# A change to a kernel

A Trainium2 kernel in raw Bass. Each change is traced through the code before it is run; then its result is given, and at the end why.

## The inputs

From the reference program:

~~~python
D_MODEL = 2048
BATCH = 1
SEQ = 256
DEPTH = 1
EPS = 1e-6
NSA_HEAD_DIM = 128
NSA_HEADS = D_MODEL // 256
NSA_KV_GROUPS = 2
NSA_HPG = NSA_HEADS // NSA_KV_GROUPS
NSA_WIDTH = NSA_HEADS * NSA_HEAD_DIM
NSA_KV_WIDTH = NSA_KV_GROUPS * NSA_HEAD_DIM
CMP_BLOCK = 32
CMP_STRIDE = 16
SLC_BLOCK = 64
SLC_TOPK = 16
WINDOW = 512
Q_BLOCK = 128
SEL_BIG = 1e6
RWKV_HEAD_DIM = 64
RWKV_HEADS = D_MODEL // 128
RWKV_WIDTH = RWKV_HEADS * RWKV_HEAD_DIM
W_RANK = 64
A_RANK = 64
G_RANK = 160
LNX_EPS = 64e-5
NSA_COLS = NSA_WIDTH + 6 * NSA_KV_WIDTH + 3 * NSA_HEADS
RWKV_COLS = 3 * RWKV_WIDTH + W_RANK + A_RANK + G_RANK
IN_COLS = NSA_COLS + RWKV_COLS
MIX_WIDTH = NSA_WIDTH + RWKV_WIDTH
MEM_TOKENS = 256
MEM_HEADS = 4
MEM_HEAD_DIM = D_MODEL // MEM_HEADS
N_GROUPS = 4
EXPERTS_PER_GROUP = 8
N_EXPERTS = N_GROUPS * EXPERTS_PER_GROUP
TOP_K_INNER = 2
EXPERT_FF = 256
kernel_name = "hymba_nsa_rwkv7_hiermoe_layer"
~~~

The reference program's inputs, by name, type and shape:

~~~text
x: float32 [1, 256, 2048]
mem: float32 [1, 256, 2048]
ln1_g: float32 [1, 2048]
w_in: float32 [1, 2048, 5944]
cmp_pos_k: float32 [1, 32, 128]
cmp_w1_k: float32 [1, 4096, 128]
cmp_w2_k: float32 [1, 128, 128]
cmp_pos_v: float32 [1, 32, 128]
cmp_w1_v: float32 [1, 4096, 128]
cmp_w2_v: float32 [1, 128, 128]
nsa_norm_g: float32 [1, 1024]
rwkv_mu: float32 [1, 3360]
rwkv_w0: float32 [1, 1024]
rwkv_w_up: float32 [1, 64, 1024]
rwkv_a0: float32 [1, 1024]
rwkv_a_up: float32 [1, 64, 1024]
rwkv_g_up: float32 [1, 160, 1024]
rwkv_k_k: float32 [1, 1024]
rwkv_k_a: float32 [1, 1024]
rwkv_r_k: float32 [1, 16, 64]
rwkv_lnx_g: float32 [1, 1024]
rwkv_lnx_b: float32 [1, 1024]
w_out: float32 [1, 2048, 2048]
ln_mem_g: float32 [1, 2048]
ln2_g: float32 [1, 2048]
wq_mem: float32 [1, 2048, 2048]
wk_mem: float32 [1, 2048, 2048]
wv_mem: float32 [1, 2048, 2048]
wo_mem: float32 [1, 2048, 2048]
ln3_g: float32 [1, 2048]
router_group_w: float32 [1, 2048, 4]
router_group_b: float32 [1, 4]
router_expert_w: float32 [1, 2048, 32]
router_expert_b: float32 [1, 32]
moe_w_gate: float32 [1, 32, 2048, 256]
moe_w_up: float32 [1, 32, 2048, 256]
moe_w_down: float32 [1, 32, 256, 2048]
lnf_g: float32 [2048]
~~~

## The kernel

This version passes the check below. Parts that the changes do not touch are left out, as marked.

~~~python
from contextlib import ExitStack
import concourse.bass as bass
from concourse import mybir
F32 = mybir.dt.float32
F32R = mybir.dt.float32r
I32 = mybir.dt.int32
ALU = mybir.AluOpType
ACT = mybir.ActivationFunctionType
AX = mybir.AxisListType
P = 128
T, D = 256, 2048
NT = T // P
NC = D // P
# ... lines 14 to 25 left out
RW = 1024
# ... lines 27 to 32 left out
UC = 256
# ... lines 34 to 38 left out
class Progress:
    def __init__(self, sem, steps):
        self.sem, self.steps, self.n = sem, list(steps), 0
        self.value = {k: i + 1 for i, k in enumerate(self.steps)}
# ... lines 43 to 49 left out
def decoder_layer(nc, x_in, mem, ln1_g, w_in, cmp_pos_k, cmp_w1_k, cmp_w2_k, cmp_pos_v, cmp_w1_v,
# ... lines 51 to 55 left out
    with ctx:
        def sem(name):
            return ctx.enter_context(nc.semaphore(name))
# ... lines 59 to 63 left out
        def over(name, at, *dims, dtype=F32R):
            return nc.alloc_sbuf_tensor_at(name, [P, *dims], dtype, offset=arena_base + 4 * at)
# ... lines 66 to 83 left out
        UN = NC * UC
        fixed = Region(0, FIXED)
        ring = fixed.take(RING, UN)
        hT_at = fixed.at
        hT = fixed.take(NC, T)
        concat_at = fixed.at
# ... lines 90 to 103 left out
        x_slot = over("tokens", start, NT, D, dtype=F32)
# ... lines 105 to 127 left out
        first_square_junk = over("first_square_junk", -(-r1.at // 8) * 8, NT, D, dtype=mybir.dt.bfloat16)
# ... lines 129 to 144 left out
        blk = over("compress_blocks", piece_at[-1], 2, CMP, 32, dtype=F32)
        r1.at = piece_at[4] + 2 * PW
# ... lines 147 to 149 left out
        zer = over("zeros", r1.at, P)[:, :]
        r1.take(P)
        diag_at = r1.at
        dg = over("norm_diagonals", diag_at, NT, P, dtype=F32)
# ... lines 154 to 171 left out
        w1_home = (kmT.rearrange("p c t -> p (c t)"), over("compress_v_weights", sm_at, UN, dtype=F32)[:, :])
# ... lines 173 to 177 left out
        hid_hi = (over("hidden_hi_low_chunks", concat_at, 8, T), over("hidden_hi_high_chunks", HI, 8, T))
        hid_lo = over("hidden_lo_chunks", hT_at, NC, T)
        pieces = [over(f"piece{i}", at, 2, PW) for i, at in enumerate(piece_at)]
        mem_square_junk = over("mem_square_junk", sm_at + UN, D, dtype=mybir.dt.bfloat16)[:, :]
        r3 = Region(keep2, ARENA)
        rwkv_hi = over("rwkv_outputs_hi", start, NC // 2, T)
        square_junk = over("square_junk", start + NC // 2 * T, NT, D, dtype=mybir.dt.bfloat16)
# ... lines 185 to 192 left out
        qmT = over("memory_queries", start, NC, T, dtype=F32)
# ... lines 194 to 196 left out
        units_at = (keep2 - UN, 0, UN, 2 * UN, 3 * UN, concat_at, ARENA - UN, hT_at)
        expert_unit = [over(f"expert_unit{i}", at, UN, dtype=F32)[:, :] for i, at in enumerate(units_at)]
        h3 = over("h3_by_chunk", start, NC, 2, NT, P)
        hs = over("entries_by_expert", start, NC, 2 * T, dtype=F32)
        r5 = Region(x_end, ARENA - UN)
        lnp, rb = r5.take(NC), r5.take(36)
        hs_pair = over("pair_entries", -(-r5.at // 8) * 8, NC, P, dtype=F32)
        rw, iota_e, not_before = r5.take(NC, 36), r5.take(2 * T), r5.take(P)
        ones, minus, lgT = r5.take(P), r5.take(P), r5.take(T)
        by_tile, upto, lg = r5.take(2, NE), r5.take(2, NE), r5.take(2, 36)
        rtmp, both_sums = r5.take(2, NE), r5.take(36)
        first_entry, last_entry, entry_sum = r5.take(2), r5.take(2), r5.take(2)
        r5.take(-(-(x_end + NC + 36) // 8) * 8 + NC * P - r5.at)
        r5.at = -(-r5.at // 8) * 8
        def take_over(name, *dims):
            v = over(name, r5.at, *dims)
            r5.take(*dims)
            return v
        late_square_junk = over("late_square_junk", entries_end, 2, NT, 512, dtype=mybir.dt.bfloat16)
        osp = [take_over(f"down_hi_lo_{i}", 2, 512) for i in range(2)]
        hid = r5.take(FF)
        thm = r5.take(FF)
        tTs = over("hidden_turned", entries_end + 2 * NT * P, 2, 2, P, dtype=F32)
        G = over("slot_onehots", r5.at, NT, 4 * CAP, dtype=F32)
        r5.take(NT, 4 * CAP)
        Gt = over("scatter_onehots", entries_end, 2, NT, P)
        G_all = over("entry_onehots", entries_end, NT, 2 * T)
        slot_weight, half_factor, factor2 = r5.take(2), r5.take(2), r5.take(2)
        round_weights, round_pos = r5.take(NT, 3), r5.take(NT, 2)
        assert r3.at <= ARENA - 2 * UN
        def gate_up_unit(i):
            return expert_unit[i].rearrange("p (g c n) -> p g c n", g=2, n=FF)
        def down_unit(i):
            return expert_unit[i].rearrange("p (c n) -> p c n", n=D)
        def unit_of(p, kind, e):
            if p >= NPAIR - 2 and kind == 2 or p == NPAIR - 1 and kind == 1:
                return 6 * NPAIR - (6 if kind == 1 else 4 if p < NPAIR - 1 else 2) + e
            if kind == 2:
                return 6 * p + 6 + e
            return 6 * p - (2 if p else 0) + (4 if p and kind else 2 * kind) + e
# ... lines 237 to 243 stand in the diff
        iota_r = r5.take(CAP)
        entry, late_entry = r5.take(2, NE), r5.take(2, NE)
        edge, base = r5.take(NE), r5.take(NE)
        gd_, ge, geq, goh = (r5.take(2, NGR) for _ in range(4))
        rmax, rtop, pg, m2, e2, w1_, w2_ = (r5.take(2) for _ in range(7))
        d8, eq8, o1, o2, c8 = (r5.take(2, EPG) for _ in range(5))
        comb = r5.take(2, NPAIR, 3)
        routed, posm = r5.take(2, NE), r5.take(2, NE)
        wtie = r5.take(EPG)
        osum = r5.take(2)
        ioti = small_i[:, 0:P]
        base_i = small_i[:, P // 2:P // 2 + NE]
        count_i = ctx.enter_context(nc.sbuf_tensor("visit_counts", [P, 4], I32))
        def slot(s):
            return ring[:, s, :]
        def unit_kc(s):
            return slot(s).rearrange("p (c n) -> p c n", n=UC)
        c_ln1, c_lnm, c_ln2, c_nsa, c_w0, c_a0, c_kk, c_ka, c_rk, c_lg, c_lb = (
            0, 16, 32, 48, 56, 64, 72, 80, 88, 96, 104)
        c_ln3 = 112
        c_mu, c_posk, c_posv = 128, 156, 188
        def col(i):
            return prm[:, i:i + 1]
        bank = [ctx.enter_context(nc.psum_tensor(f"bank{i}", [P, 512], F32)) for i in range(8)]
        def b2(i, n=2):
            return bank[i][:, :].rearrange("p (a b) -> p a b", a=n)
        win = w_in[0].rearrange("(c p) n -> p c n", p=P)
        R0 = NSA_COLS
        units = []
        def wcols(w, c0):
            return w[:, :, c0:c0 + UC]
        units.append(("misc", win, R0 + 3 * RW))
        units.append(("misc2", win, None))
        def rkv(g):
            for j in range(3):
                units.append((("rkv", g, j), win, R0 + j * RW + g * UC))
# ... lines 280 to 295 left out
        for w, i in mem_units:
            units.append(((w, i), wkm if w == "mk" else wvm, i * UC))
# ... lines 298 to 302 left out
        index = {k: n for n, k in enumerate(keys)}
        LOOPS = (("wout", w_out[0]), ("wq", wq_mem[0]), ("wo", wo_mem[0]))
        NLU = D // UC
# ... lines 306 to 356 left out
            k for g in range(NGRP) for k in
            [("X0", g, 0), ("AM", g, 1, 0), ("X0", g, 1), ("AM", g, 1, 1)]
            + [("AM", g, lv) for lv in LV if lv > 1]])
        SUMMED = {"na": 16, "n2": 24, "n3": 32, "nf": 40}
        squared = sem("act_squared")
        NORMS = ("n1", "nm", "na", "n2", "n3")
        fills = {k: (4 if k == "na" else 8) for k in NORMS}
        act_n = Progress(sem("act_norm"), [k for n in NORMS + ("nf",) for k in ([("n1", q, tt) for tt in range(NT) for q in ("sq", "sqrt")]
                                               if n == "n1" else ([] if n in SUMMED else [(n, "sq")]) + [(n, "sqrt")])])
        dve_n = Progress(sem("dve_norm"), [k for n in NORMS for k in
                                           ([("n3", "out", 0), ("n3", "out", 1), ("n3", "var"), ("n3", "out", 2),
                                             ("n3", "out", 3), ("n3", "factor")] + [("n3", "out", f) for f in range(4, 8)]
                                            if n == "n3" else
                                            [(n, "var"), (n, "factor" if n == "n2" else "diag")] * (n != "n1")
                                            + [("n1", k, tt) for tt in range(NT) for k in ("var", "diag")] * (n == "n1")
                                            + [(n, "out", f) for f in range(fills[n]) if n == "n1"])]
                         + [("nf", "var")] + [("nf", "out", f) for f in range(8)])
        act_h1 = Progress(sem("tokens_hi"), range(8))
        act_mh = Progress(sem("mem_hi"), range(8))
        dve_ml = Progress(sem("mem_lo"), range(8))
        pe_n = Progress(sem("pe_norm"), [(n, f) for n in NORMS for f in range(fills[n])])
        HT = [(h, tt) for h in range(NH) for tt in range(NT)]
        NHT = len(HT)
        pe_a = Progress(sem("pe_nsa"), ["h", "sum", "kv"] + [
            k for i in range(NHT + 2) for k in
            ([("s", i)] if i < NHT else []) + ([("t", i - 1)] if 0 < i <= NHT else [])
            + ([("o", i - 2)] if i > 1 else [])])
        dve_a = Progress(sem("dve_nsa"), ["cube", "gelu", "kcmp"] + [
            k for i in range(NHT) for k in (("m", i), ("p", i))])
        act_a = Progress(sem("act_nsa"), ["hcw", "hc", "th"] + [
            k for i in range(NHT + 2) for k in
            ([("e", i)] if i < NHT else []) + ([("t", i - 1)] if 0 < i <= NHT else [])
            + ([("o", i - 2)] if i > 1 else [])])
        pool_a = Progress(sem("pool_nsa"), ["blk"])
        pe_loop = sem("pe_loop")
        loop_full = [sem(f"loop_raw_full{i}") for i in range(2)]
# ... lines 393 to 398 stand in the diff
        def loop_source(wv_, n, i, s):
            if n == 1:
                return wv_[:, :, bass.ds((2 * i + s) * UC, UC)]
            k = NC // 2 * (s ^ (n == 0))
            return wv_[:, k:k + NC // 2, bass.ds((2 * i) * UC, WC)]
        def loop_slot(n, s):
            return unit_kc(s) if n == 1 else slot(s).rearrange("p (c n) -> p c n", n=WC)
        MEM_ORDER = [("s", 0), ("s", 1), ("t", 0), ("s", 2), ("o", 0), ("t", 1), ("s", 3), ("o", 1),
                     ("t", 2), ("t", 3), ("o", 2), ("o", 3)]
        pe_m = Progress(sem("pe_mem"), [k for w, h in MEM_ORDER
                                        for k in ([(w, h, 0), (w, h, 1)] if w == "s" else [(w, h)])])
        dve_m = Progress(sem("dve_mem"), [k for h in range(MH) for k in
                                          [("m", h, 0), ("m", h, 1), ("p", h, 0), ("p", h, 1)]])
        act_m = Progress(sem("act_mem"), [k for w, h in MEM_ORDER
                                          for k in ([("e", h, 0), ("e", h, 1)] if w == "s" else [(w, h)])])
        def score_bank(h, tt):
            return bank[2 - 2 * (h % 2) + tt]
        def turned_bank(h):
            return bank[4 + 3 * (h % 2)]
        def output_banks(h):
            return (2, 3) if h % 2 else (5, 6)
        pe_r = Progress(sem("pe_router"), ["flat", "logits", "pos", "cnt"])
        dve_r = Progress(sem("dve_router"), ["h3lo", "flat", "gd", "goh", "m2", "routed", "all", "base", "posm", "ovi", "weights"])
        act_r = Progress(sem("act_router"), [("h3hi", i) for i in range(NLU // 2)] + ["flat", "ge", "e2"])
        unit_full = [sem(f"expert_unit{i}_full") for i in range(NSLOT)]
        pe_gu, pe_dq = sem("moe_gate_up_half"), sem("moe_down_quarter")
        last_down = [[sem(f"last_down{k}_quarter{q}_full") for q in range(4)] for k in range(2)]
        onehot_g = sem("moe_slot_onehot")
        pe_hs, act_hs, dve_hs = sem("moe_gathered"), sem("moe_gathered_odd"), sem("moe_gathered_even")
        act_pair, dve_pair, pool_pair = sem("moe_first_pair_odd"), sem("moe_first_pair_even"), sem("moe_pair_copied")
        pe_gt, dve_gt = sem("moe_slots_known"), sem("moe_slots_copied")
        act_th, dve_h1, dve_hid = sem("moe_tanh"), sem("moe_hidden_1"), sem("moe_hidden")
        pe_trh, act_tT = sem("moe_hidden_transposed"), sem("moe_hidden_copied")
        act_os, dve_os = sem("moe_down_hi"), sem("moe_down_lo")
        pe_sc, dve_sc = sem("moe_scattered"), sem("moe_added")
        over_full, over_done = sem("round_weights_full"), sem("round_pair_done")
# ... lines 435 to 439 left out
        SRC_NA, SRC_N2, SRC_MEM = 1, 5, 13
# ... lines 441 to 468 left out
        def piece_half(p, part):
# ... lines 470 to 472 left out
            return piece_buffer(p)[:, part, :].rearrange("p (c n) -> p c n", n=UC if keys[n][0] in TOKMAJOR else P)
# ... lines 474 to 495 left out
        def _(sp):
            def load(n):
                key, src, c0 = units[n]
                if n >= 2:
                    sp.wait_ge(piece_lo, 4 * (n - 2) + 4)
                if key == "misc2":
                    sp.dma_start(raw_unit(n)[:, :, 32:56], win[:, :, 2560:2584]).then_inc(s_gates, 16)
                    src, dst = win[:, :, R0 + 3 * RW + 256:R0 + 3 * RW + 288], raw_unit(n)[:, :, 0:32]
                else:
                    src, dst = wcols(src, c0), raw_unit(n)
                sp.dma_start(dst, src).then_inc(raw_full[n % 2], 16)
# ... lines 507 to 512 left out
            for w, r, n in rows:
                src = (rwkv_r_k[0].rearrange("(a b) d -> a (b d)", b=2) if w is None
                       else w[0].rearrange("(a b) -> a b", b=P))
                sp.dma_start(tA[r:r + n, 0, 0:P], src).then_inc(s_prm, 16)
# ... lines 517 to 543 left out
            for i, (w) in enumerate((cmp_w1_k, cmp_w1_v)):
                sp.dma_start(w1_home[i].rearrange("p (l f) -> p l f", l=CMP),
                             w[0].rearrange("(l d) f -> d l f", d=HD)).then_inc(s_w1[i], 16)
            for i, w in enumerate((cmp_w2_k, cmp_w2_v)):
# ... lines 548 to 550 left out
            def load_unit(expert, kind, i, full):
                if kind < 2:
                    for gu, src in enumerate((moe_w_gate, moe_w_up)):
                        w = src[0, bass.ds(expert, 1)].rearrange("e (p c) n -> p (e c) n", p=P)
                        sp.dma_start(gate_up_unit(i)[:, gu], w[:, kind * (NC // 2):kind * (NC // 2) + NC // 2, :])\
                            .then_inc(full, 16)
                else:
                    w = moe_w_down[0, bass.ds(expert, 1)].rearrange("e (c p) n -> p (e c) n", p=P)
# ... lines 559 to 563 left out
            for n, (_, w) in enumerate(LOOPS):
# ... lines 565 to 651 left out
        def _(pe):
            PASSES = ((0, 0), (0, 1), (1, 0))
            def hidden_x(part, c):
                return hid_lo[:, c] if part else hid_hi[c // 8][:, c % 8]
            def product(k):
# ... lines 657 to 668 left out
                if key == "misc2":
# ... lines 670 to 672 left out
                    for t, (x_, w_) in enumerate(PASSES):
                        mm = pe.matmul(b[0:56, 0:T], w(w_)[:, c % 4, :], hidden_x(x_, c),
# ... lines 675 to 678 left out
                if key[0] in TOKMAJOR:
                    if r == 0:
                        pe.matmul(b2(n % 2, 4), zer, bc(zer.unsqueeze(1), 4, P), start=True, stop=False)
                    half = k % 8 // 4
                    c = 4 * (p % 4) + k % 4
                    for x_, w_ in PASSES:
                        mm = pe.matmul(b[:, half * UC:half * UC + UC], hidden_x(x_, c)[:, half * P:half * P + P],
                                       w(w_)[:, k % 4, :], start=False, stop=r == 2 * NC - 1 and x_ == 1)
                else:
                    half, c = divmod(r, NC)
                    for t, (x_, w_) in enumerate(PASSES):
                        mm = pe.matmul(b[:, half * T:half * T + T], w(w_)[:, k % 8, :], hidden_x(x_, c),
# ... lines 691 to 699 left out
            def norm_transpose(name, f, src, by, free, place=part):
# ... lines 701 to 703 left out
                for j in range(4):
                    c = 4 * c4 + j
                    mm = pe.matmul(bank[4 + f % 4][:, j * P:j * P + P], src[:, tt, c * P:c * P + P], by[:, tt, :],
                                   start=True, stop=True)
                mm.then_inc(*pe_n.mark((name, f)))
            def token_transpose(name, f, added, free):
                tt, c4 = part(f)
                pe.wait_ge(out_loop, added + f + 3)
# ... lines 712 to 735 left out
            def head_sums(b, src):
                for pi in range(2):
                    for tt in range(NT):
                        at = 2 * (NT * pi + tt)
                        mm = pe.matmul(bank[b][:, at:at + 2], src[:, pi, tt * P:tt * P + P], heads2, start=True, stop=True)
                return mm
            def head_spread(b, src):
                for pi in range(2):
                    for tt in range(NT):
                        o = slice(tt * P, tt * P + P)
                        mm = pe.transpose(b2(b)[:, pi, o], src[:, pi, o], ident)
                return mm
            for g in range(NGRP):
# ... lines 749 to 774 left out
                for tt in range(NT):
                    for k, c, pi in pairs(tt):
                        for r in HEADS:
                            pe.matmul(b2(2 + 2 * tt, 4)[r, k, :].rearrange("p (a b) -> p a b", a=2),
# ... lines 779 to 785 left out
                for tt in range(NT):
                    for k, c, pi in pairs(tt):
                        for r in HEADS:
                            mm = pe.matmul(b2(3 + 3 * tt, 4)[r, k, :].rearrange("p (a b) -> p a b", a=2),
# ... lines 790 to 792 left out
                for lv in LV:
# ... lines 794 to 799 left out
                    for k in range(8):
                        for r in HEADS:
                            mm = pe.matmul(b2(2, 8)[r, k, :], AM[r, k // 4, k % 4, :], X[r, 0, k // 4, k % 4, :],
# ... lines 803 to 808 left out
                    if lv < 5:
                        for k in range(8):
                            for r in HEADS:
                                mm = pe.matmul(b2(5, 8)[r, k, :], X[r, 1, k // 4, k % 4, :], Ps[r, k // 4, k % 4, :],
                                               start=True, stop=True)
                        mm.then_inc(*pe_rw.mark(("X", g, lv, 0)))
                    for k in range(8):
                        for r in HEADS:
                            mm = pe.matmul(b2(7, 8)[r, k, :], Ps[r, k // 4, k % 4, :], X[r, 1, k // 4, k % 4, :],
# ... lines 818 to 988 left out
                if 0 < i <= NHT:
                    nsa_transposes(i - 1)
                    gap2()
                if i > 1:
                    nsa_values(i - 2)
                    gap2()
            gap2()
            pe.wait_ge(*dve_n.at(("na", "diag")))
            for f in range(4):
                norm_transpose("na", f, ya, dg, None)
            pe.wait_ge(*act_proj.at(keys[-1]))
            pe.nop().then_inc(out_loop, 2)
            def looped_tokens(n, src, src_ready, turn=0):
                for q in range(PAIRS):
                    pe.wait_ge(out_loop, n * NLU + max(2, 2 * q))
                    for s in range(2):
                        for h in range(2):
                            pe.wait_ge(loop_lo, 4 * q + 2 * (NLU * n + s) + h + 1)
                            pe.wait_ge(src_lo, src_ready[s])
                            for half in range(2):
                                b = bank[2 * (q % 2) + half][:, :]
                                for c in range(NC // 4):
                                    cc = NC // 2 * (s ^ turn) + NC // 4 * h + c
                                    for k, (x_, y_) in enumerate(PASSES):
                                        end = s + h == 2 and c == NC // 4 - 1 and k == 2
                                        mm = pe.matmul(b, src(x_, cc)[:, half * P:half * P + P],
                                                       lspl[2 * s + h][:, y_, c * WC:c * WC + WC],
                                                       start=s + h + c + k == 0, stop=end)
                                if s + h == 2 and half == 0:
                                    mm.then_inc(pe_first, 1)
                        mm.then_inc(pe_loop, 1)
            def looped_turned(n, src, src_ready):
                with pe.Fori(0, NLU // 2) as i:
                    for s in range(2):
                        pe.wait_ge(out_loop, n * NLU + s + 1 + 2 * i)
                        for h in range(2):
# ... lines 1025 to 1036 stand in the diff
                    return over_concat[:, c, :]
                return over_hT[:, c, :] if c < NC // 2 else rwkv_hi[:, c - NC // 2, :]
            def normed(x_, c):
                return (over_concat, over_hT)[x_][:, c, :]
# ... lines 1041 to 1047 stand in the diff
                for tt in range(NT):
                    if h >= 2:
                        pe.wait_ge(*act_m.at(("e", h - 2, tt)))
                    for j in range(4):
                        mm = pe.matmul(score_bank(h, tt)[:, 0:T], qmT[:, 4 * h + j, tt * P:tt * P + P],
                                       kmT[:, 4 * h + j, :], start=j == 0, stop=j == 3)
                    mm.then_inc(*pe_m.mark(("s", h, tt)))
            def memory_transposes(h):
                pe.wait_ge(*dve_m.at(("p", h, 1)))
                if h >= 2:
                    pe.wait_ge(*act_m.at(("t", h - 2)))
                for mt in range(2):
                    for tt in range(NT):
                        mm = pe.transpose(turned_bank(h)[:, mt * T + tt * P:mt * T + tt * P + P],
                                          mp[:, h % 2, tt, mt * P:mt * P + P], ident)
                mm.then_inc(*pe_m.mark(("t", h)))
            def memory_values(h):
                pe.wait_ge(*act_m.at(("t", h)))
                if h == 1:
                    for tt in range(NT):
                        pe.wait_ge(*act_m.at(("e", 2, tt)))
                elif h >= 2:
                    pe.wait_ge(src_lo, SRC_MEM + h - 1)
                for j in range(4):
                    for mt in range(2):
                        mm = pe.matmul(bank[output_banks(h)[j // 2]][:, (j % 2) * T:(j % 2) * T + T],
                                       vm[:, mt, (4 * h + j) * P:(4 * h + j) * P + P], mpT[:, h % 2, mt, :],
                                       start=mt == 0, stop=mt == 1)
                mm.then_inc(*pe_m.mark(("o", h)))
            for what, h in MEM_ORDER:
                if what == "s":
                    memory_scores(h)
                elif what == "t":
                    memory_transposes(h)
                else:
                    memory_values(h)
            looped_tokens(2, normed, (SRC_MEM + MH // 2, SRC_MEM + MH))
# ... lines 1085 to 1116 left out
            for src, at in ((routed, 0), (upto, 64)):
                for tt in range(NT):
                    mm = pe.matmul(bank[0][:, at:at + NE], ones, src[:, tt, :], start=tt == 0, stop=tt == 1)
# ... lines 1120 to 1152 left out
            def gate_up(p, q):
                half = q // 2
                def place(e):
                    return unit_of(p, half, e) % NSLOT
                if q % 2 == 0:
                    for e in range(2):
                        pe.wait_ge(unit_full[place(e)], 32 * (unit_of(p, half, e) // NSLOT + 1))
# ... lines 1160 to 1162 left out
                elif q % 2 == 0:
                    pe.wait_ge(pool_pair, 2 * p + half - 1)
# ... lines 1165 to 1209 left out
            def scattered(b, f, q, turn):
                for half in range(2):
                    mm = pe.matmul(bank[b][:, :], Gt[:, turn, f % 2, :], osp[q % 2][:, half, :],
                                   start=half == 0, stop=half == 1)
# ... lines 1214 to 1292 left out
        def _(act):
# ... lines 1294 to 1298 left out
            def sumsq(name, src, n, junk):
                for tt in range(NT):
                    ins = A(junk, src[:, tt, 0:n], ACT.Square, accum_out=rms_s[:, tt:tt + 1])
# ... lines 1302 to 1305 left out
            def copy_out(n):
# ... lines 1307 to 1309 left out
                if key == "misc":
                    ins = nc.scalar.copy(zraw[:, 0:2, 1:T + 1], b2(i))
# ... lines 1312 to 1314 left out
                elif key[0] == "rkv":
                    act.wait_ge(*(dve_rw.at(("mix", key[1] - 1)) if key[1] else dve_c.at("mixm")))
                    ins = nc.scalar.copy(zraw[:, 2 * key[2]:2 * key[2] + 2, 1:T + 1], b2(i))
                else:
# ... lines 1319 to 1321 left out
                    elif key[0] == "mv":
                        dst = vm[:, :, j * UC:j * UC + UC]
# ... lines 1324 to 1327 left out
                    ins = nc.scalar.copy(dst, b2(i))
# ... lines 1329 to 1383 left out
            for g in range(NGRP):
# ... lines 1385 to 1389 left out
                for pi in range(2):
                    cw, ca = 2 * g + pi, 8 + 2 * g + pi
                    A(tA[:, pi, :], b2(2)[:, pi, :], ACT.Tanh, bias=prm2[:, cw:cw + 1], scale=0.5)
                    ins = A(tB[:, pi, :], b2(3)[:, pi, :], ACT.Tanh, bias=prm2[:, ca:ca + 1], scale=0.5)
# ... lines 1394 to 1475 left out
            for i in range(NHT + 2):
# ... lines 1477 to 1492 left out
                if 0 < i <= NHT:
# ... lines 1494 to 1497 left out
                        act.wait_ge(*pe_a.at(("o", i - 3)))
                    t_ = pT[:, (i - 1) % 2]
                    nc.scalar.copy(flat(t_[:, 0:4]).rearrange("p (a b) -> p a b", a=2)[:, :, 0:nk], b2(5)[:, :, 0:nk])
                    nc.scalar.copy(t_[0:NCMP, 4, :], bank[6][0:NCMP, 0:P]).then_inc(*act_a.mark(("t", i - 1)))
                    if i == NHT:
                        rwkv_outputs_hi(1).then_inc(src_hi, 1)
                    gap2()
                if i > 1:
                    h, tt = HT[i - 2]
                    act.wait_ge(*pe_a.at(("o", i - 2)))
                    nc.scalar.copy(ya[:, tt, h * P:h * P + P], bank[7][:, 0:P]).then_inc(*act_a.mark(("o", i - 2)))
                    act.wait_ge(*act_a.at(("o", i - 2)))
                    if i > 2:
                        act.wait_ge(squared, i - 2)
                    A(junk, ya[:, tt, h * P:h * P + P], ACT.Square, accum_out=rms_p[:, tt, h:h + 1])\
                        .then_inc(squared, 1)
                    gap2()
            def loop_half(s, h):
                nc.scalar.copy(lspl[2 * s + h][:, 0, :], slot(s)[:, h * HU:h * HU + HU]).then_inc(loop_hi, 1)
            def loop_weights(at, s):
                act.wait_ge(loop_full[s], 8 * at + 16)
                for h in range(2):
                    loop_half(s, h)
            def squares(i, n):
                for tt in range(NT):
                    act.wait_ge(out_loop, n * NLU + tt + 3 + 2 * i)
                    if n and i >= 2:
                        act.wait_ge(squared, SUMMED["n2"] + NT * (i - 2) + tt + 1)
                    A(late_square_junk[:, i % 2, tt, :] if n else square_junk[:, tt, bass.ds(i * WC, WC)], x[:, tt, bass.ds(i * WC, WC)], ACT.Square,
                      accum_out=rms_p[:, tt, bass.ds(i, 1)]).then_inc(squared, 1)
            def loop_stream(n, out_copy=False, last=False, square_last=True):
                def step(i, s, weights):
                    if out_copy or weights:
                        act.wait_ge(pe_loop, 2 * i + n * NLU + s + 1)
                    if out_copy:
# ... lines 1533 to 1539 stand in the diff
                        squares(i, n)
                if last:
                    for i in range(PAIRS):
                        for s in range(2):
                            step(i, s, i < PAIRS - 1)
                        if i < PAIRS - 1:
                            tokens_hi(i)
                    return
                with act.Fori(0, NLU // 2 - 1) as i:
                    for s in range(2):
                        step(i, s, True)
                step(NLU // 2 - 1, 0, not last)
                step(NLU // 2 - 1, 1, False)
            def tokens_hi(i):
                for tt in range(NT):
                    ins = A(h3_part(0, tt, i), x_part(tt, i), ACT.Copy)
                ins.then_inc(*act_r.mark(("h3hi", i)))
            act.wait_ge(loop_full[0], 16)
            act.wait_ge(piece_read, PIECES - 2)
            loop_half(0, 0)
            root("na")
            gap2()
            for f in range(4):
                normed_hi("na", f, c_nsa, lambda c: over_hT[:, c, :]).then_inc(src_hi, 1)
            loop_half(0, 1)
            loop_weights(0, 1)
            loop_stream(0, square_last=False)
            for f in range(8):
                normed_hi("n2", f, c_ln2, lambda c: over_concat[:, c, :]).then_inc(src_hi, 1)
                if f == 5:
                    squares(NLU // 2 - 1, 0)
            loop_weights(NLU, 1)
            root("n2")
            loop_stream(1, out_copy=True)
            act.wait_ge(*dve_n.at(("n2", "factor")))
            for what, h in MEM_ORDER:
# ... lines 1576 to 1587 left out
                else:
                    act.wait_ge(*pe_m.at(("o", h)))
                    for j in range(2):
                        ins = nc.scalar.copy(over_concat[:, 4 * h + 2 * j:4 * h + 2 * j + 2, :], b2(output_banks(h)[j]))
# ... lines 1592 to 1609 left out
            def gathered(q, first):
# ... lines 1611 to 1615 left out
                for e in range(2):
                    ins = nc.scalar.copy(hs_pair[:, o, e * CAP:e * CAP + CAP], hs[:, o, bass.ds(first[e], CAP)])
# ... lines 1618 to 1620 left out
            def hidden(b):
                return nc.scalar.copy(tTs[:, b, :, :], b2(b, 4)[:, 0:2, :])
# ... lines 1623 to 1688 left out
        def _(dve):
# ... lines 1690 to 1709 left out
            def normed_out(name, f, gcol):
                tt, c4 = part(f)
                dve.wait_ge(*pe_n.at((name, f)))
                g_ = prm[:, gcol + 4 * c4:gcol + 4 * c4 + 4].unsqueeze(2)
                V.tensor_tensor(hT[:, 4 * c4:4 * c4 + 4, tt * P:tt * P + P], b2(4 + f % 4, 4), bc(g_, 4, P), ALU.mult)\
# ... lines 1715 to 1776 left out
            V.tensor_scalar(gates, b2(3, 16)[:, 0:2, 0:24], 0.5, 0.5, ALU.mult, ALU.add).then_inc(*dve_c.mark("gates"))
            dve.wait_ge(*pool_c.at("masks"))
            for g in range(NGRP):
# ... lines 1780 to 1797 left out
                V.tensor_copy(by_head(tI), bc(small_k.unsqueeze(2), 8, CH)).then_inc(*dve_rw.mark(("kn", g)))
# ... lines 1799 to 1811 left out
                V.tensor_tensor(tF, tF, b2(5), ALU.mult)
# ... lines 1813 to 1831 left out
                V.tensor_tensor(tI, b2(6), zv, ALU.mult).then_inc(*dve_rw.mark(("tI", g)))
                m2_ = bc(flat(M2).unsqueeze(1), 4, P)
                def masked(dst, b):
                    return V.tensor_tensor(dst.rearrange("p a b c -> p a (b c)"), b2(b, 4), m2_, ALU.mult)
                for tt in range(NT):
                    dve.wait_ge(*pe_rw.at(("G", g, tt)))
                    masked(AB[:, tt], 2 + 2 * tt)
                    link(V.tensor_tensor(X[:, 0, tt], b2(5 + 2 * tt, 8)[:, 0:4, :], bc(M0.unsqueeze(1), 4, CH), ALU.mult))
                    V.tensor_tensor(X[:, 0, tt], X[:, 0, tt], bc(id64.unsqueeze(1), 4, CH), ALU.add)\
# ... lines 1841 to 1885 left out
                V.tensor_copy(by_head(tC), bc(small_v.unsqueeze(2), 8, CH)).then_inc(*dve_rw.mark(("vn", g)))
                dve.wait_ge(*pe_rw.at(("vb", g)))
                link(V.tensor_tensor(tB, tB, b2(4), ALU.mult))
# ... lines 1889 to 1893 left out
                V.tensor_tensor(concatT[:, 8 + 2 * g:10 + 2 * g, :], tB, b2(5), ALU.mult)\
# ... lines 1895 to 1927 left out
            for i in range(NHT + 2):
                if i < NHT:
# ... lines 1930 to 1936 left out
                    V.tensor_tensor(s2, b2(2 + i % 2)[:, :, 0:nk], bc(biasw[:, tt, 0:nk].unsqueeze(1), 2, nk), ALU.add)
# ... lines 1938 to 1955 left out
                    V.tensor_tensor(p2, p2, bc(c_[:, 1:3].unsqueeze(2), 2, nk), ALU.mult)\
                        .then_inc(*dve_a.mark(("p", i)))
                if 0 < i <= NHT:
                    gap2()
                    if i == NHT:
                        dve.wait_ge(src_hi, 1)
                        V.tensor_tensor(over_concat[:, NC // 2:, :], concatT[:, NC // 2:, :], rwkv_hi[:, :, :].bitcast(F32),
                                        ALU.subtract).then_inc(src_lo, 1)
                if i > 1:
                    gap2()
            gap2()
            for p in range(issued2[0], PIECES):
                piece_rest(p)
            def loop_half(at, s, h):
                dve.wait_ge(loop_hi, 2 * at + 2 * s + h + 1)
                sl, r = lspl[2 * s + h], h * HU
                V.tensor_tensor(sl[:, 1, :], slot(s)[:, r:r + HU], sl[:, 0, :].bitcast(F32), ALU.subtract)\
                    .then_inc(loop_lo, 1)
            def loop_weights(at, s):
                for h in range(2):
                    loop_half(at, s, h)
            everything = slice(None)
            diagonals("na", NH * HD)
            loop_half(0, 0, 0)
            for f in range(4):
                dve.wait_ge(src_hi, SRC_NA + f + 1)
                normed_lo(f, c_nsa, lambda c: over_concat[:, c, :], lambda c: over_hT[:, c, :]).then_inc(src_lo, 1)
            loop_half(0, 0, 1)
            loop_weights(0, 1)
            def tokens_lo(i):
                dve.wait_ge(*act_r.at(("h3hi", i)))
                for tt in range(NT):
                    ins = V.tensor_tensor(h3_part(1, tt, i), x_part(tt, i), h3_part(0, tt, i).bitcast(F32), ALU.subtract)
                return ins
            def loop_stream(n, residual=True, last=False):
                def step(i, s, weights):
                    if residual and s == 1:
                        for tt in range(NT):
                            if tt == 0:
                                dve.wait_ge(pe_first, i + PAIRS * (n // 2) + 1)
                            else:
# ... lines 1997 to 2002 stand in the diff
                    for i in range(PAIRS):
                        for s in range(2):
                            if last and s and i:
                                tokens_lo(i - 1)
                            step(i, s, i < PAIRS - 1 or (s == 0 and not last))
                    return
                with dve.Fori(0, NLU // 2 - 1) as i:
                    for s in range(2):
                        step(i, s, True)
                step(NLU // 2 - 1, 0, not last)
                step(NLU // 2 - 1, 1, False)
            dve.wait_ge(s_x, 16)
            loop_stream(0)
            for f in range(8):
                dve.wait_ge(src_hi, SRC_N2 + f + 1)
                normed_lo(f, c_ln2, lambda c: over_hT[:, c, :], lambda c: over_concat[:, c, :]).then_inc(src_lo, 1)
            rms_var("n2", D)
            loop_weights(NLU, 1)
            link(rms_factor("n2"))
            V.tensor_scalar(query_minus, rms_r, -MHD ** -0.5, None, ALU.mult)
            V.tensor_scalar(query_factor, rms_r, MHD ** -0.5, None, ALU.mult).then_inc(*dve_n.mark(("n2", "factor")))
            dve.wait_ge(*dve_n.at(("n2", "factor")))
            loop_stream(1, residual=False)
            def output_lo(h):
                dve.wait_ge(*act_m.at(("o", h)))
                for j in range(2):
                    o = (everything, slice(4 * h + 2 * j, 4 * h + 2 * j + 2), everything)
                    ins = V.tensor_tensor(over_hT[o], b2(output_banks(h)[j]), over_concat[o].bitcast(F32), ALU.subtract)
                ins.then_inc(src_lo, 1)
            for h in range(MH):
                st = mst[:, h % 2]
                for tt in range(NT):
                    dve.wait_ge(*pe_m.at(("s", h, tt)))
                    if h >= 2:
                        dve.wait_ge(*act_m.at(("e", h - 2, tt)))
# ... lines 2038 to 2068 left out
            def first_only(dst, eq, w):
                n = w.shape[-1]
                link(TT(dst, eq, bc(w.unsqueeze(1), 2, n), ALU.mult))
                link(V.tensor_reduce(rtop, dst, AX.X, ALU.max))
                link(TT(dst, dst, bc(rtop.unsqueeze(2), 2, n), ALU.is_equal))
# ... lines 2074 to 2078 left out
            TT(gd_, lg[:, :, 0:NGR], bc(rmax.unsqueeze(2), 2, NGR), ALU.subtract).then_inc(*dve_r.mark("gd"))
            dve.wait_ge(*dve_r.at("gd"))
            link(V.tensor_scalar(geq, gd_, 0.0, None, ALU.is_equal))
            link(TT(goh, geq, bc(wtie[:, 0:NGR].unsqueeze(1), 2, NGR), ALU.mult))
            link(V.tensor_reduce(rtop, goh, AX.X, ALU.max))
            TT(goh, goh, bc(rtop.unsqueeze(2), 2, NGR), ALU.is_equal).then_inc(*dve_r.mark("goh"))
# ... lines 2085 to 2087 left out
            link(TT(tmp, lge, bc(goh.unsqueeze(2), 2, EPG, NGR), ALU.mult))
            link(V.tensor_reduce(d8, tmp, AX.X, ALU.add))
            link(V.tensor_reduce(rmax, d8, AX.X, ALU.max))
            link(TT(d8, d8, bc(rmax.unsqueeze(2), 2, EPG), ALU.subtract))
# ... lines 2092 to 2096 left out
            link(TT(eq8, d8, bc(m2.unsqueeze(2), 2, EPG), ALU.is_equal))
            first_only(o2, eq8, wtie)
            link(TT(eq8, o1, o2, ALU.add))
            for t in range(NT):
                ins = TT(routed[:, t].rearrange("p (g j) -> p g j", g=NGR), bc(goh[:, t].unsqueeze(2), NGR, EPG),
                         bc(eq8[:, t].unsqueeze(1), NGR, EPG), ALU.mult)
# ... lines 2103 to 2120 left out
            def slot_numbers():
                link(TT(late_entry, entry, bc(edge.unsqueeze(1), 2, NE), ALU.is_gt))
                link(TT(posm, entry, bc(base.unsqueeze(1), 2, NE), ALU.subtract))
# ... lines 2124 to 2133 left out
            def expert_weights():
# ... lines 2135 to 2145 left out
                link(TT(c8, o1, bc(w1_.unsqueeze(2), 2, EPG), ALU.mult))
                link(TT(eq8, o2, bc(w2_.unsqueeze(2), 2, EPG), ALU.mult))
                link(TT(c8, c8, eq8, ALU.add))
                V.tensor_copy(comb[:, :, :, 0], bc(rms_r.unsqueeze(2), 2, NPAIR))
                for t in range(NT):
                    for e in range(2):
                        ins = TT(comb[:, t, :, 1 + e].rearrange("p (g j) -> p g j", g=NGR), bc(goh[:, t].unsqueeze(2), NGR, EPG // 2),
                                 bc(c8[:, t].rearrange("p (j e) -> p e j", e=2)[:, e].unsqueeze(1), NGR, EPG // 2), ALU.mult)
                ins.then_inc(*dve_r.mark("weights"))
            def pair_copied(o, first):
                for e in range(2):
                    ins = V.tensor_copy(hs_pair[:, o, e * CAP:e * CAP + CAP], hs[:, o, bass.ds(first[e], CAP)])
# ... lines 2158 to 2227 left out
            with dve.If(nov > 0):
                dve.wait_ge(squared, SUMMED["nf"] - 4)
                V.tensor_copy(osum[:, 0:1], osum[:, 1:2]).then_inc(over_done, 1)
                with dve.Fori(0, ROUNDS - 1) as r:
# ... lines 2232 to 2236 left out
                    TT(late_entry, entry, bc(edge.unsqueeze(1), 2, NE), ALU.is_gt).then_inc(over_base, 1)
                    dve.wait_ge(over_base, r * 5 + 3)
                    TT(posm, entry, bc(base.unsqueeze(1), 2, NE), ALU.subtract).then_inc(over_base, 1)
                    dve.wait_ge(over_base, r * 5 + 4)
                    TT(posm, posm, late_entry, ALU.mult).then_inc(over_base, 1)
                    with dve.Fori(0, NPAIR) as j:
# ... lines 2243 to 2245 left out
                        V.tensor_copy(round_weights, comb[:, :, bass.ds(j, 1), :].rearrange("p t o c -> p t (o c)"))
                        V.tensor_copy(round_pos, posm[:, :, bass.ds(j * 2, 2)]).then_inc(over_g, 1)
                        dve.wait_ge(over_g, v * 2 + 1)
                        for tt in range(NT):
                            ins = TT(G[:, tt, 0:P].rearrange("p (e s) -> p e s", s=CAP), bc(iota_r.unsqueeze(1), 2, CAP),
                                     bc(round_pos[:, tt, :].unsqueeze(2), 2, CAP), ALU.is_equal)
                        ins.then_inc(over_g, 1)
                        pair_copied(slice(0, NC), [dve.value_load(base_i[0:1, bass.ds(j * 2 + e, 1)], min_val=0,
# ... lines 2254 to 2278 left out
        def _(pool):
# ... lines 2280 to 2292 left out
            for k, B in enumerate((2, 4, 8, 16, 32, 64)):
# ... lines 2294 to 2325 left out
            for g in range(NGRP):
                def level(lv, t0, t1):
                    n = 4 * (t1 - t0)
                    a = AB[:, t0:t1].rearrange("p a b c d -> p (a b) c d")[:, :, 0, :]
                    return G_.tensor_tensor(AM[:, t0:t1].rearrange("p a b c -> p (a b) c"), a,
                                            bc(MTk[:, lv, :].unsqueeze(1), n, CH), ALU.mult)
                for tt in range(NT):
                    pool.wait_ge(*dve_rw.at(("G", g, tt)))
                    link(G_.tensor_tensor(X[:, 1, tt], AB[:, tt, :, 0, :], bc(MTk[:, 0, :].unsqueeze(1), 4, CH), ALU.mult))
                    G_.tensor_tensor(X[:, 1, tt], X[:, 1, tt], bc(id64.unsqueeze(1), 4, CH), ALU.add)\
# ... lines 2336 to 2342 left out
            for i in range(2):
                G_.memset(blk[:, i, :, 2 * NCMP:], 0.0)
                for n in range(NG):
                    kv = kvc[:, 2 * i + n, :].rearrange("p (m r) -> p m r", r=STRIDE)
                    for lh in range(2):
                        o = blk[:, i, lh * 16:lh * 16 + 16, n * NCMP:n * NCMP + NCMP].rearrange("p l c -> p c l")
                        c0 = (c_posk, c_posv)[i] + lh * 16
                        ins = G_.tensor_tensor(o, kv[:, lh:lh + NCMP, :],
                                               bc(prm[:, c0:c0 + 16].unsqueeze(1), NCMP, 16), ALU.add)
# ... lines 2352 to 2377 left out
            def copied_pair(p):
                first = [pool.value_load(base_i[0:1, 2 * p + e:2 * p + e + 1], min_val=0, max_val=2 * T - CAP)
                         for e in range(2)]
                for half in range(2):
                    pool.wait_ge(pe_gu, 2 * p + half - 1)
                    o = slice(NC // 2 * half, NC // 2 * half + NC // 2)
                    for e in range(2):
                        ins = G_.tensor_copy(hs_pair[:, o, e * CAP:e * CAP + CAP], hs[:, o, bass.ds(first[e], CAP)])
# ... lines 2386 to 2407 left out
def kernel(**inputs):
# ... lines 2409 to 2418 left out
    for i, (shape, dtype) in enumerate(_OUTS):
# ... lines 2420 to 2425 left out
~~~

## The check

Each version is built for the chip and then run in the instruction-level simulator with its race detector on. The run must end, and the outputs must be finite and agree with the reference within bounds. A version can fail by a data race, a semaphore race, a deadlock, NaN or inf, wrong values, a read of memory that it has not written, or a refusal by the build. The simulator fills memory that was never written with NaN and refuses most reads of bytes that still belong to an earlier tile.

## Change 1, to the kernel above

~~~diff
--- before.py
+++ after.py
@@ -237,7 +237,8 @@
         assert sorted(unit_of(p, k, e) for p in range(NPAIR) for k in range(3) for e in range(2)) == list(range(6 * NPAIR))
         lspl = [over(f"loop_split{i}", at, 2, HU) for i, at in
                 enumerate((2 * UN, 3 * UN, ARENA - 2 * UN, ARENA - UN))]
-        over_hT, over_concat = over("act_over_hT", hT_at, NC, T), over("act_over_concat", concat_at, NC, T)
+        both = over("act_lo_hi", hT_at, 2, NC, T)
+        over_hT, over_concat = both[:, 0], both[:, 1]
         lnf = expert_unit[unit_of(NPAIR - 1, 0, 0) % NSLOT][:, 0:D]
         final_junk = over("final_square_junk", units_at[unit_of(NPAIR - 1, 0, 0) % NSLOT] + D, 8, 512,
                           dtype=mybir.dt.bfloat16)
@@ -393,6 +394,7 @@
         loop_hi, loop_lo = sem("loop_hi"), sem("loop_lo")
         src_hi, src_lo = sem("loop_activations_hi"), sem("loop_activations_lo")
         out_loop = sem("loop_copied")
+        query_low = sem("query_low_copied")
         pe_first = sem("pe_loop_first_tile")
         PAIRS = NLU // 2
         WC = 2 * UC
@@ -1025,12 +1027,13 @@
                             pe.wait_ge(loop_lo, 4 * i + 2 * (NLU * n + s) + h + 1)
                             pe.wait_ge(src_lo, src_ready[h])
                             for half in range(2):
-                                b = bank[2 * s + half][:, 0:UC]
+                                b = bank[2 * s + half]
                                 for c in range(NC // 2):
-                                    for k, (x_, y_) in enumerate(PASSES):
-                                        at = c * UC + half * P
-                                        mm = pe.matmul(b, lspl[2 * s + h][:, y_, at:at + P], src(x_, NC // 2 * h + c),
-                                                       start=h + c + k == 0, stop=h == 1 and c == NC // 2 - 1 and k == 2)
+                                    cc, at = NC // 2 * h + c, c * UC + half * P
+                                    pe.matmul(b2(2 * s + half), lspl[2 * s + h][:, 0, at:at + P], src[:, :, cc, :],
+                                              start=h + c == 0, stop=False)
+                                    mm = pe.matmul(b[:, UC:2 * UC], lspl[2 * s + h][:, 1, at:at + P], src[:, 1, cc, :],
+                                                   start=False, stop=h == 1 and c == NC // 2 - 1)
                         mm.then_inc(pe_loop, 1)
             def mixed(x_, c):
                 if x_:
@@ -1041,7 +1044,7 @@
             looped_tokens(0, mixed, (SRC_NA, SRC_N2), turn=1)
             for f in range(8):
                 token_transpose("n2", f, 0, lambda i: (src_lo, SRC_N2 + i + 1))
-            looped_turned(1, normed, (SRC_N2 + 4, SRC_MEM))
+            looped_turned(1, both, (SRC_N2 + 4, SRC_MEM))
             def memory_scores(h):
                 if h == 0:
                     pe.wait_ge(out_loop, 2 + 2 * NLU)
@@ -1533,7 +1536,7 @@
                         for half in range(2):
                             ins = nc.scalar.copy(qmT[:, bass.ds(4 * i + 2 * s + half, 1), :],
                                                  bank[2 * s + half][:, 0:UC].unsqueeze(1))
-                        ins.then_inc(out_loop, 1)
+                        ins.then_inc(query_low, 1)
                     if weights:
                         loop_weights(2 * i + n * NLU + 2, s)
                     if not out_copy and s == 1 and (weights or square_last):
@@ -1997,6 +2000,12 @@
                                 dve.wait_ge(pe_loop, 2 * i + n * NLU + 2)
                             xs = x[:, tt, bass.ds(i * WC, WC)]
                             V.tensor_tensor(xs, xs, bank[2 * (i % 2) + tt][:, :], ALU.add).then_inc(out_loop, 1)
+                    if not residual:
+                        dve.wait_ge(query_low, 2 * i + s + 1)
+                        for half in range(2):
+                            o = qmT[:, bass.ds(4 * i + 2 * s + half, 1), :]
+                            ins = V.tensor_tensor(o, o, bank[2 * s + half][:, UC:2 * UC].unsqueeze(1), ALU.add)
+                        ins.then_inc(out_loop, 1)
                     if weights:
                         loop_weights(2 * i + n * NLU + 2, s)
                 if residual:
~~~

### Trace

1. The hunks, in order.
- Hunk 1: `over_hT` and `over_concat` become `both[:, 0]` and `both[:, 1]` of one float32r tensor `act_lo_hi`, shape [P, 2, NC, T], at `hT_at`.
- Hunk 2: new semaphore `query_low`.
- Hunk 3: in `looped_turned`, three passes per chunk become two matmuls: a 512-column one into `b2(2*s+half)`, and a 256-column one into `b[:, UC:2*UC]`. Banks 0 to 3, now at full width.
- Hunk 4: the call passes `both` in place of `normed`.
- Hunk 5: ScalarE's copy into `qmT` increments `query_low`, not `out_loop`.
- Hunk 6: VectorE, for `not residual`, waits on `query_low`, adds the upper bank half into `qmT` and increments `out_loop`.

2. Do the two views keep their bytes? `hT_at = fixed.at`, `hT = fixed.take(NC, T)`, `concat_at = fixed.at`, so `concat_at = hT_at + 16*256 = hT_at + 4096` words. `both[:, 1]` starts 4096 words after `hT_at`, which is `concat_at`. The default dtype of `over` is F32R, as before. No space is added. Every later user (`mixed`, `normed`, `normed_hi`, `normed_lo` and `output_lo` among them) goes through the same two Python names or through `both` itself, so writers and readers share the tensor `act_lo_hi`.

3. Which part is hi and which is lo for n = 1? ScalarE: `normed_hi("n2", f, c_ln2, lambda c: over_concat[:, c, :])`. VectorE: `normed_lo(f, c_ln2, lambda c: over_hT..., lambda c: over_concat...)`. So `both[:, 0]` is lo and `both[:, 1]` is hi, agreeing with `normed`, where `x_ = 0` gives `over_concat`. For weights, `lspl[...][:, 0]` is ScalarE's copy (hi) and `[:, 1]` is the subtraction (lo).
- Old passes (x_, y_): (0,0) x_hi·w_hi, (0,1) x_hi·w_lo, (1,0) x_lo·w_hi.
- New first matmul: w_hi against `src[:, :, cc, :]`; columns 0:256 get x_lo·w_hi, columns 256:512 get x_hi·w_hi.
- New second matmul: w_lo against `src[:, 1, cc, :]`, x_hi·w_lo, into columns 256:512.
ScalarE copies columns 0:256, VectorE adds 256:512. All three terms arrive, summed in fp32.

4. Shapes. `b2(i)` is [P, 2, 256], 512 fp32 values, 2 KiB. The Trainium skill's page "PSUM — Partial Sum Buffer" allows one matmul output up to one bank of 512 fp32 columns; this fills it exactly. The moving operand is [P, 2, 256] with an outer step of 4096 elements inside one partition row of 8192 elements, well inside a 16-bit step. `looped_tokens` issues `WC` = 512-wide float32r moving operands and `bc(zer.unsqueeze(1), 4, P)` is a 3-D one; here the element count is 512 and the output is contiguous. `cc` runs 0..7 for h = 0 and 8..15 for h = 1; `at` reaches 7*256+128+128 = 2048, unchanged.

5. Are the written-bits right? Per bank, order is h = 0: c = 0..7, then later h = 1: c = 0..7. `start=h + c == 0` is true only on the first wide matmul. It clears the bits of that bank, overwrites all 512 columns and sets their bits. The narrow matmul then adds on 256:512. The other `half` uses another bank, so no second start lands in an open group. `stop` is set only on the final narrow matmul, covering 256:512; no matmul that writes columns 0:256 has the flag. The same page states that the last flag has no effect on the chip and that a synchronised read of a partial sum is allowed. The next trip restarts the whole bank. Whether the builder checks for a closed group is not printed.

6. Are both halves of `src` ready at the wide matmul? `pe.wait_ge(src_lo, src_ready[h])` with (9, 13). `SRC_N2 = 5` precedes the eight `normed_lo` increments, each behind `dve.wait_ge(src_hi, SRC_N2 + f + 1)`. The old code read hi and lo of the same `cc` after the same wait; the bytes read per h are identical, so the wait covers the same writers.

7. `out_loop` counts. PE's nop gives 2; loop 0 adds 4×2 = 8, total 10. Loop 1, NLU = 8, i = 0..3, s = 0..1: one increment per step, formerly ScalarE's, now VectorE's. VectorE's `loop_stream(1, residual=False)` runs `Fori(0, 3)` with both s, then `step(3, 0, ...)` and `step(3, 1, False)`: 8 steps, total 18 = `2 + 2 * NLU`, matching `memory_scores`. `query_low` runs 1..8; the waits `2*i + s + 1` give 1, 2 at i = 0, 3, 4 at i = 1, 7, 8 at i = 3. ScalarE alone increments it, in its FIFO order.

8. Bank reuse. PE waits `out_loop >= 8 + s + 1 + 2i`: (0,0) 9, (0,1) 10, (1,0) 11, (1,1) 12, (3,0) 15, (3,1) 16. Value 11 is VectorE's add of step (0,0), which reads banks 0 and 1 after ScalarE's copies (`query_low >= 1`). So the rewrite of banks 0, 1 at (1,0) follows both readers. Value 15 is step (2,0), 16 is step (2,1). Each matches its banks.

9. Two engines in one bank? VectorE reads banks 2s, 2s+1 after `query_low` marks ScalarE's second copy complete, the last of two on a strict FIFO queue. ScalarE's next copy (i, 1) reads banks 2, 3 while VectorE may read 0, 1. ScalarE's return to banks 0, 1 waits `pe_loop >= 2(i+1) + 9`, behind PE's wait on VectorE's increment. VectorE's order after PE's writes is transitive: `pe_loop`, ScalarE copy, `query_low`. No bank is shared in time.

10. The add on `qmT`. `o` is written by ScalarE at the same index `4*i + 2*s + half` (0..15) under the same name, and read after the `query_low` wait. One SBUF fp32 input, one PSUM input, fp32 output: legal for VectorE. The two adds touch different chunks; neighbours `loop_half` write `lspl`, disjoint. PE's reads of `qmT` and its score writes into banks 2, 3, then 0, 1, come after `out_loop >= 18`, VectorE's last add. `bass.ds` with a `Fori` register in VectorE appears as well in `round_pos`; the static i = 3 form is ScalarE's own.

11. A cycle? VectorE step (i, s) waits `query_low`, then `loop_hi` for the next weights. ScalarE step (i, s) waits `pe_loop`, copies, then loads weights. PE (i, s) needs `loop_lo` from VectorE step (i-1, s) and `out_loop` from the same step. For (0,0): `loop_lo >= 17, 18` come from loop 0's last `step(3, 0)`; (0,1): 19, 20 from `loop_weights(NLU, 1)`, ahead of the new waits. PE's waits point to an earlier step, and within a step ScalarE waits for PE and VectorE for ScalarE, never the other way round. ScalarE's `squares` waits on `out_loop` values up to 10, reached in loop 0. ScalarE's later writes to `over_concat` follow `pe_m ("o", h)`, after PE finished the loop.

12. Weighing. Values, counts and bank order close. The riskiest new access is VectorE's read of `bank[2 * s + half][:, UC:2 * UC]` with the in-place add on `qmT`; `dve.wait_ge(query_low, 2 * i + s + 1)` closes it on the front, and `pe.wait_ge(out_loop, n * NLU + s + 1 + 2 * i)` closes it against the rewrite. The remaining doubt is the lower half of each bank having no stop flag, which the printed lines do not show to be refused. The forecast is a pass.

Verdict before the run: it passes the check (chance of passing: 80 in 100).

### Result

The version passed the check. It also gave the right result on a Trainium2 chip.

## Why change 1 passed

A near version read memory that it had not written, or went out of bounds:

~~~text
RuntimeError: Attempt to read data for sbuf tensor normed_lo_hi_7135 (id: 54) accessed memory that's potentially conflicting with
  - act_over_hT_90 (line 65, 
~~~

From that version to this one:

~~~diff
--- before.py
+++ after.py
@@ -238,5 +238,6 @@
         lspl = [over(f"loop_split{i}", at, 2, HU) for i, at in
                 enumerate((2 * UN, 3 * UN, ARENA - 2 * UN, ARENA - UN))]
-        over_hT, over_concat = over("act_over_hT", hT_at, NC, T), over("act_over_concat", concat_at, NC, T)
+        both = over("act_lo_hi", hT_at, 2, NC, T)
+        over_hT, over_concat = both[:, 0], both[:, 1]
         lnf = expert_unit[unit_of(NPAIR - 1, 0, 0) % NSLOT][:, 0:D]
         final_junk = over("final_square_junk", units_at[unit_of(NPAIR - 1, 0, 0) % NSLOT] + D, 8, 512,
@@ -1041,5 +1042,4 @@
             def normed(x_, c):
                 return (over_concat, over_hT)[x_][:, c, :]
-            both = over("normed_lo_hi", hT_at, 2, NC, T)
             looped_tokens(0, mixed, (SRC_NA, SRC_N2), turn=1)
             for f in range(8):
~~~

The wide matmul reads `src[:, :, cc, :]`, lo and hi in one access pattern, so both halves must lie in one tensor. That is where the change could most easily break.

The rule comes from the check and the message: the simulator refuses most reads of bytes that still belong to another tile. The near version kept `over_hT` and `over_concat` as `act_over_hT` and `act_over_concat`, and laid a third tensor, `over("normed_lo_hi", hT_at, 2, NC, T)`, over the same bytes. `normed_lo` and `normed_hi` wrote under the old names, and nothing printed writes `normed_lo_hi`. The message names that pair: a read of `normed_lo_hi_7135` conflicting with `act_over_hT_90`. The reader is likely the first wide matmul of `looped_turned`, whose first half is the lo part at `hT_at`; the message gives no instruction.

The line `over_hT, over_concat = both[:, 0], both[:, 1]` closes it: writers and reader share `act_lo_hi`. The addresses hold because `concat_at` follows `hT = fixed.take(NC, T)`, 16 × 256 = 4096 words on. In the kernel before the change, `normed` read through the same two names that were written.

The near version addressed the same bytes, so its refusal concerns which tensor owns them, not where they lie; no chip run of it is shown.

The trace in hindsight. Step 2 decided it: "writers and readers share the tensor `act_lo_hi`", exactly what the near version lacked. One clause of step 11 is too wide: the waits of `squares` on `out_loop` stop at 10 only for n = 0; for n = 2 the printed formula gives 19 to 26, values the change leaves as they were because loop 1 still ends at 18. Recounted: `out_loop` 2 + 8 = 10, then 18; PE waits 9 to 16; `query_low` 1 to 8; `loop_lo` 17 to 20 at i = 0.

The result settles the doubt of steps 5 and 12: columns 0:256 without a stop flag were accepted by build and simulator, and the chip run gave the right result. Step 6 rested on left-out bodies of `normed_hi` and `normed_lo`.

To carry over. When a change merges two hand-placed SBUF tensors so that one operand spans both, check that the writers' names become views of the merged tensor, and that the two offsets are adjacent. A new alias over the same bytes that nothing writes is refused by the simulator at its first read, unless that is one of the reads it does not refuse (the check says it refuses most).
